# A change to a kernel

A Trainium2 kernel in raw Bass. Each change is traced through the code before it is run; then its result is given, and at the end why.

## The inputs

From the reference program:

~~~python
D_MODEL = 1024
BATCH = 1
SEQ = 512
DEPTH = 2
N_MEM = 256
HEAD_DIM = 64
ROPE_DIM = HEAD_DIM // 4
ROPE_THETA = 500000.0
RMS_EPS = 1e-6
N_TOK_HEADS = 12
N_MEM_HEADS = 4
MIX_WIDTH = (N_TOK_HEADS + N_MEM_HEADS) * HEAD_DIM
MEM_Q = N_MEM_HEADS * HEAD_DIM
D_FF = ((8 * D_MODEL // 3 + 255) // 256) * 256
Q_BLOCK = 128
DSA_KV_RANK = 128
DSA_NOPE = HEAD_DIM - ROPE_DIM
IDX_HEADS = 8
IDX_DIM = 64
DSA_TOPK_MAX = 256
DSA_COLS = [N_TOK_HEADS * HEAD_DIM, DSA_KV_RANK, ROPE_DIM,
            IDX_HEADS * IDX_DIM, IDX_DIM, IDX_HEADS, MEM_Q]
NSA_GROUPS = 2
NSA_HPG = N_TOK_HEADS // NSA_GROUPS
CMP_LEN = 32
CMP_STRIDE = 16
CMP_HIDDEN = 128
SLC_LEN = 64
SLC_TOP_MAX = 16
WIN = 512
NSA_Q_BLOCK = 64
FORCE_SCORE = 1e9
NSA_KV = NSA_GROUPS * HEAD_DIM
NSA_COLS = [N_TOK_HEADS * HEAD_DIM, NSA_KV, NSA_KV, NSA_KV, NSA_KV, NSA_KV, NSA_KV,
            N_TOK_HEADS * 3, MEM_Q]
N_A = (DEPTH + 1) // 2
N_B = DEPTH // 2
N_MIXERS = 2
N_GLA_LAYERS = (DEPTH + 1) // 2
def setup_inputs(seed=0):
    out = dict(first_inputs(seed))
    for name, value in second_inputs(seed + 1).items():
        if name != "x":
            out[name + "_2"] = value
    return out
def setup_inputs(seed=0):
    import zlib
    import numpy as np
    out = dict(_drawn_inputs(seed))
    spreads = {}
    factors = {'mem_norm': 8.0,
     'dsa_ckv_norm': 4.453,
     'nsa_cmp_pos_k': 64.0,
     'gla_b_gate_up_2': 8.0,
     'swa_sinks_2': 8.0,
     'ffn_norm': 3.913,
     'nsa_cmp_pos_v': 5.606,
     'nsa_cmp_k_w1': 4.038,
     'nsa_cmp_k_w2': 3.84}
    for name, (base, spread) in spreads.items():
        noise = np.random.default_rng([zlib.crc32(name.encode()), seed]).standard_normal(out[name].shape)
        drawn = base * np.exp(spread * noise) if base else spread * noise
        out[name] = __import__('jax').numpy.asarray(drawn.astype(out[name].dtype))
    for name, factor in factors.items():
        out[name] = (out[name] * factor).astype(out[name].dtype)
    return out
~~~

## The kernel

This version passes the check below. Parts that the changes do not touch are left out, as marked.

~~~python
from contextlib import ExitStack
import numpy as np
import concourse.bass as bass
from concourse import mybir
F32 = mybir.dt.float32
F32R = mybir.dt.float32r
BF16 = mybir.dt.bfloat16
I32 = mybir.dt.int32
ALU = mybir.AluOpType
ACT = mybir.ActivationFunctionType
AX = mybir.AxisListType
P = 128
SEQ, D, N_MEM, DEPTH = 512, 1024, 256, 2
KT = D // P
TT = SEQ // P
HD, ROPE = 64, 16
TOK_HEADS, MEM_HEADS = 12, 4
RANK, IDX_HEADS, IDX_DIM, TOPK = 128, 8, 64, 128
# ... lines 19 to 27 left out
EPS = 1e-6
# ... lines 29 to 33 left out
GAINS = ["attn0", "attn1", "ffn0", "ffn1", "final", "mem0", "mem1", "mixpre0", "mixpre1", "mixpost0",
         "mixpost1", "mlppre0", "mlppre1", "mlppost0", "mlppost1", "swa_b_out", "swa_b_q"]
EXTRA = ["ckv", "gla_b0", "gla_b1", "gla_b2", "gla_b3", "gla_n0", "gla_n1", "swa_bk", "swa_bv"]
N_COLS = len(GAINS) * KT + len(EXTRA)
# ... lines 38 to 40 left out
              ("split", 1), ("split", 2), ("gate", 7), ("norm", 3), ("split", 3)]
GLA_QK = ["gk0", "gk1", "gq0", "gq1", "gk2", "gk3", "gq2", "gq3"]
# ... lines 43 to 50 stand in the diff
            jobs += [("ks", 1), ("kc", 1), ("vc", 1), ("kw", 1), ("q1.0", 1), ("rope.ks", 0), ("q1.1", 1), ("cmp_hk", 0), ("rope.kw", 0)]
            jobs += [("q1.2", 1), ("cmp_hv", 0), ("q1.3", 1), ("cmp_k", 0), ("cmp_v", 0), ("rope.q1.0", 0), ("q1.4", 1), ("rope.q1.1", 0)]
            jobs += [("q1.5", 1), ("rope.q1.2", 0), ("vsw.a", 0), ("rope.q1.3", 0), ("vsw.b", 2), ("rope.q1.4", 0), ("gates", 1), ("rope.q1.5", 0)]
            jobs += [("qmem1.0", 1), ("gatesT", 0), ("qmem1.1", 1)]
        jobs += [(f"cat{l}.{j}", 0) for j in range(KT)]
        jobs += [(f"wo{l}.{j}", 1) for j in range(KT)]
        jobs += [(f"up{l}.{j}", 1) for j in range(2 * FT)]
        jobs += [(f"down{l}.{j}", 3) for j in range(KT)]
    jobs += [(name, 1) for name in ["glr"] + GLA_QK]
    for h in range(4):
        jobs += [(f"gv{h}.a", 0), (f"gv{h}.b", 2)]
# ... lines 62 to 144 left out
def program(nc, A):
    with ExitStack() as ctx:
        def sb(name, shape, dt=F32, where=ctx):
            return where.enter_context(nc.sbuf_tensor(name, shape, dt))
        def sem(name):
            return ctx.enter_context(nc.semaphore(name))
        with ExitStack() as s:
            mem_hi1 = sb("mem_hi1", [P, KT, N_MEM], F32R, s)
            mem_lo1 = sb("mem_lo1", [P, KT, N_MEM], F32R, s)
            memx = sb("memx", [P, KT, N_MEM], where=s)
            mem_hi = [sb("mem_hi0", [P, KT, N_MEM], F32R, s), mem_hi1]
            mem_lo = [sb("mem_lo0", [P, KT, N_MEM], F32R, s), mem_lo1]
        with ExitStack() as s:
            q0 = sb("q0", [P, 8, SEQ], where=s)
            q_dsa = sb("q_dsa", [P, TOK_HEADS, SEQ], F32R, s)
            k_dsa = [sb(f"k_dsa_{part}", [P, SEQ], F32R, s) for part in ("hi", "lo")]
            dsa_v = sb("dsa_v", [P, TT, HD], where=s)
            dsa_mask = sb("dsa_mask", [P, TT, SEQ], BF16, s)
            qmem0 = sb("qmem0", [P, 2, SEQ], where=s)
# ... lines 164 to 168 left out
            with ExitStack() as s2:
                table_c = sb("table_c", [P, SEQ], where=s2)
                table_s = sb("table_s", [P, SEQ], where=s2)
                ckv = sb("ckv", [P, SEQ], where=s2)
                ckv_n = sb("ckv_n", [P, SEQ], where=s2)
                dsa_k = sb("dsa_k", [P, SEQ], where=s2)
                qidx = sb("qidx", [P, 4, SEQ], where=s2)
                kx = sb("kx", [P, SEQ], where=s2)
                kidx2 = sb("kidx2", [P, SEQ], where=s2)
                widx = sb("widx", [P, TT, IDX_HEADS], where=s2)
                score = [sb(f"score{qt}", [P, (qt + 1) * P], where=s2) for qt in range(1, TT)]
# ... lines 180 to 262 left out
        sq = sb("sq", [P, 2, SEQ])
        sqacc = sb("sqacc", [P, SEQ])
        diag = sb("diag", [P, SEQ])
        spare = sb("spare", [P, SEQ])
# ... lines 267 to 271 left out
        rope_c = sb("rope_c", [P, SEQ])
        rope_s = sb("rope_s", [P, SEQ])
        masks = sb("masks", [P, 2 * P + TT * 32])
        masks_b = sb("masks_b", [P, 2 * P + TT * 32], BF16)
        ident_b = sb("ident_b", [P, P], BF16)
        ones = sb("ones", [P, P])
        eps = sb("eps", [P, 1])
        cols = sb("cols", [P, N_COLS])
        w_uk = sb("w_uk", [P, P])
        w_uv = sb("w_uv", [P, HD])
        sinks = sb("sinks", [P, 16])
        nsinks = sb("nsinks", [P, 16])
# ... lines 284 to 289 left out
        mean_sq = sb("mean_sq", [P, TT])
        both_gains = sb("both_gains", [P, KT])
# ... lines 292 to 298 left out
        bank = [ctx.enter_context(nc.psum_tensor(f"bank{b}", [P, SEQ], F32)) for b in range(8)]
# ... lines 300 to 304 left out
        def index_bank(n):
            return bank[2 + n % 6]
        late_sum_bank, late_inverse_bank = bank[6], bank[7]
# ... lines 308 to 314 left out
        consts_in, mem_in, x_in = sem("consts_in"), sem("mem_in"), [sem(f"x_in{k}") for k in range(KT)]
# ... lines 316 to 322 left out
        consts_made = sem("consts_made")
        sq_done, sq_added = sem("sq_done"), sem("sq_added")
        mem_rounded, mem_split, kidx_copied, turned = sem("mem_rounded"), sem("mem_split"), sem("kidx_copied"), sem("turned")
# ... lines 326 to 331 left out
        gained_sq_done, gained_sq_added = sem("gained_sq_done"), sem("gained_sq_added")
        x_normed, m_scaled = sem("x_normed"), sem("m_scaled")
# ... lines 334 to 340 stand in the diff
        scores_ready, max_ready, probs_ready = sem("scores_ready"), sem("max_ready"), sem("probs_ready")
        transposed, pv_done, o_done = sem("transposed"), sem("pv_done"), sem("o_done")
# ... lines 343 to 359 left out
        def col(name, k=0):
            n = GAINS.index(name) * KT + k if name in GAINS else len(GAINS) * KT + EXTRA.index(name)
            return cols[:, n:n + 1]
        def wait_evacuated(eng, name, later=0):
            n = JOB[name]
            eng.wait_ge(evacuated[n % 2], n // 2 + 1 + later)
        def wait_product(eng, name, later=0):
            chunks = dict(JOBS)[name]
            if chunks:
                eng.wait_ge(chunks_used, CHUNK[name] + chunks + later)
            else:
                eng.wait_ge(small_done, SMALL[name] + 1)
        def of(name):
# ... lines 373 to 378 stand in the diff
        def rope_tile(name):
            if name == "kx":
                return kx[:, :], kx[:, :], rope_t0
            if name.startswith("qidx"):
                t = qidx[:, int(name[4]), :]
# ... lines 384 to 409 left out
        def _(sp):
            def load(t, per=0, i=0):
                if per or t >= RAW:
                    sp.wait_ge(lo_ready, t - RAW + 1 + per * i)
                src = A["weights"][t] if not per else \
# ... lines 415 to 431 left out
        def _(pool):
# ... lines 433 to 436 left out
            def rests(t, end):
                while t < end and t % RING:
                    rest(t)
                    t += 1
                loops = (end - t) // RING
                if loops:
                    with pool.Fori(0, loops) as i:
                        for u in range(RING):
                            rest(t + u, RING, i)
                for t in range(t + loops * RING, end):
                    rest(t)
            def stage(hh, kind, pair, u, i):
# ... lines 449 to 457 left out
                if kind.startswith("nsa"):
                    src = q1[rows, bass.ds(i + 3 * int(kind[3]), 1), :].rearrange("p a n -> p (a n)")
# ... lines 460 to 462 left out
                src = q[:, bass.ds(head + hh + 2 * i, 1), :].rearrange("p a n -> p (a n)")
# ... lines 464 to 467 left out
            def add_sink(kind, pair, u, i):
                head, four = heads_before(kind, u), slice(slot_of(kind, u), slot_of(kind, u) + TT)
                pool.wait_ge(sink_ready, head + 1 + 2 * i)
                nc.gpsimd.tensor_tensor(oscale[:, four], psum_p[:, four], sinkexp[:, four], ALU.add).then_inc(sum_ready, 1)
# ... lines 472 to 480 left out
            def add_normed(name):
# ... lines 482 to 485 left out
                for k in range(1, KT, 2):
                    pool.wait_ge(m_scaled, KT * b + k + 1)
                    nc.gpsimd.tensor_tensor(x[:, k, :], x[:, k, :], tmp[:, k % 2, :], ALU.add).then_inc(x_added[1], 1)
# ... lines 489 to 492 left out
            def norms(start, names):
                for name in names:
                    end = CHUNK[FIRST[name]] + AHEAD
                    rests(start, end)
# ... lines 497 to 500 left out
            def index_scores(qt, between):
                n = (qt + 1) * P
# ... lines 503 to 524 stand in the diff
                                                (STREAMS[2], "mix1.0", 26, 40, ["mlppre1"])):
                end = CHUNK[after] + AHEAD
                rests(start, end - 1)
                start = end
                def first_pair_then_all(at):
                    pool.wait_ge(q_split, first)
                    attention_begin(at)
                    rests(end - 1, end)
# ... lines 533 to 538 left out
        def _(pe):
# ... lines 540 to 563 left out
            def column_tile(name, hs=(h_hi, h_lo), n=SEQ, last=True, norm=None, cat=None):
                t = CHUNK[name]
                bank_free(JOB[name])
                chunk_ready(t)
                for k in range(0 if norm else KT):
                    if cat == "gla":
                        pe.wait_ge(go_split, k + 1)
                    elif cat:
                        wait_evacuated(pe, f"{cat}.{k}")
                    r = three(of(name)[:, 0:n], slot(t, k), (hs[0][:, k, :], hs[1][:, k, :]), k == 0, last and k == KT - 1)
                if norm:
                    r = after_norm(of(name)[:, 0:n], t, hs, norm)
                if last:
                    r.then_inc(chunks_used, 1)
            def token_tiles(name, chunks, tiles, hs=(h_hi, h_lo)):
                t = CHUNK[name]
                assert t % RING < RING - 1
                bank_free(JOB[name])
                chunk_ready(t + 1)
                for n, a in enumerate(tiles):
                    for k in range(KT):
                        w = [part[:, t % RING:t % RING + 2, k * P:(k + 1) * P] for part in (w_hi, w_lo)]
                        xs = (hs[0][:, k, a * P:(a + 1) * P], hs[1][:, k, a * P:(a + 1) * P])
                        out = of(name)[:, n * 2 * P:(n + 1) * 2 * P].rearrange("p (c n) -> p c n", c=2)
                        r = three(out, w, xs, k == 0, k == KT - 1, swap=True)
                r.then_inc(*((chunks_used, 2) if chunks else (small_done, 1)))
# ... lines 590 to 621 left out
            def sum_squares(name, n=SEQ):
                b = 9 * SUMS.index(name)
                pe.wait_ge(sq_added, b + 9)
                sum_of("memsum" if name == "mem" else f"sum.{name}", [sqacc], n, name not in GAINED and name != "mem")
# ... lines 626 to 632 stand in the diff
                by_token = {"mem": rstd_mcol, "mixpre0": mean_sq}.get(name, inv_root)
                spread(x_root_bank if name == "x" else late_inverse_bank, by_token, tiles).then_inc(late_inverse, 1)
# ... lines 635 to 637 left out
                wait_evacuated(pe, name)
                nc.tensor.matmul(of(job)[:, :], perm[:, :], rope_tile(name)[0], start=True, stop=True).then_inc(small_done, 1)
# ... lines 640 to 646 stand in the diff
                                     (kidx2 if o else kx)[o:o + HD, 0:(qt + 1) * P], start=True, stop=True).then_inc(idx_ready, 1)
            def scores(kind, pair, u, i):
# ... lines 649 to 655 left out
                if compressed(kind, u):
                    nc.tensor.matmul(out[:, 0:P], ident_b[:, :], masks_b[:, 2 * P:3 * P], start=True, stop=False)
# ... lines 658 to 785 left out
            pe.sem_inc(transposed, 2)
            pe.sem_inc(pv_done, 2)
            pe.wait_ge(consts_made, 1)
            def memory_keys(l, j):
                pe.wait_ge(mem_split, KT * (l + 1))
                column_tile(f"mk{l}.{j}", (mem_hi[l], mem_lo[l]), N_MEM)
            def around(name, middle):
                t = CHUNK[name]
                bank_free(JOB[name])
                chunk_ready(t)
                for k in range(KT):
                    if k in middle:
                        middle[k]()
                    r = three(of(name)[:, :], slot(t, k), (h_hi[:, k, :], h_lo[:, k, :]), k == 0, k == KT - 1)
                r.then_inc(chunks_used, 1)
            def turn(name):
# ... lines 802 to 829 stand in the diff
            bank_free(JOB["dsa_v"])
# ... lines 831 to 840 stand in the diff
            column_tile("q0.0")
            column_tile("q0.1")
            pe.wait_ge(idx_relu, 3 * IDX_HEADS)
            for j in range(2, 6):
                turn(f"q0.{j - 2}")
                column_tile(f"q0.{j}")
            turn("q0.4")
            around("qmem0.1", {2: lambda: turn("q0.5")})
            pe.wait_ge(roped, 11)
# ... lines 850 to 1004 left out
            for l in range(DEPTH):
                if l == 1:
# ... lines 1007 to 1016 left out
                    def banks_free():
                        for j in (KT - 2, KT - 1):
                            wait_evacuated(pe, f"sq{j}")
# ... lines 1020 to 1031 left out
        def _(act):
# ... lines 1033 to 1042 left out
            def product(name, c=None):
                n = dict(JOBS)[name]
                if n:
                    split_ahead(CHUNK[name] + n - 1)
                wait_product(act, name)
            def move(name, out, src=None, func=ACT.Copy, **how):
                product(name)
                nc.scalar.activation(out, of(name)[:, 0:SEQ] if src is None else src, func, **how).then_inc(evacuated[JOB[name] % 2], 1)
            def square(k, name, src, n=SEQ, ready=None, later=0):
# ... lines 1052 to 1058 stand in the diff
                    nc.scalar.activation(root[:, :], inv_root[:, :], ACT.Sqrt).then_inc(root_ready, 1)
                    return
                product(job)
# ... lines 1062 to 1068 left out
            def call(func):
                nc.scalar.activation(nmax[:, 8:9], eps[:, 0:1], func)
            def move_now(name, out, src=None, **how):
                wait_product(act, name)
                nc.scalar.activation(out, of(name)[:, 0:SEQ] if src is None else src, ACT.Copy, **how).then_inc(evacuated[JOB[name] % 2], 1)
# ... lines 1074 to 1086 stand in the diff
                    if h + 1 < IDX_HEADS:
                        relu(h + 1)
                    if h in between:
# ... lines 1090 to 1097 stand in the diff
                for part, hi, _ in both_heads(kind, j, tile):
                    nc.scalar.activation(hi, part, ACT.Copy).then_inc(q_rounded, 1)
# ... lines 1100 to 1102 left out
            def exponentials(kind, pair, u, i):
# ... lines 1104 to 1108 left out
                if compressed(kind, u):
                    nc.scalar.activation(prob[:, g % 2, 0:P], c_shift[:, :, :].rearrange("p a c -> p (a c)"), ACT.Exp).then_inc(probs_ready, 1)
# ... lines 1111 to 1114 left out
                if kind.startswith("swa") and u % TT == TT - 1:
                    four = slice(s4 - TT + 1, s4 + 1)
                    act.wait_ge(sink_shifted, heads_before(kind, u) + 1 + 2 * i)
                    nc.scalar.activation(sinkexp[:, four], sink_shift[:, four], ACT.Exp).then_inc(sink_ready, 1)
# ... lines 1119 to 1164 left out
            def up_relu(l, half):
                t0, n0 = CHUNK[f"mup{l}{half}.0"], JOB[f"mup{l}{half}.0"]
                c0 = 2 * FT + HALF_FT * (2 * l + half)
                def body(i, ahead):
                    for f in range(4):
# ... lines 1170 to 1172 left out
                        nc.scalar.activation(sq[:, f % 2, :], bank[(n0 + f) % 2][:, :], ACT.Relu).then_inc(relu_done, 1)
# ... lines 1174 to 1176 left out
            def down(prefix, per_tile, step, name, src):
                t0, n0 = CHUNK[f"{prefix}.0"], JOB[f"{prefix}.0"]
                def body(i, ahead):
                    for j in range(step):
                        for c in range(per_tile):
                            ahead(j * per_tile + c)
                        act.wait_ge(evacuated[(n0 + j) % 2], (n0 + j) // 2 + 1 + step // 2 * i)
                        act.wait_ge(sq_added, 9 * SUMS.index(name) + j + step * i)
# ... lines 1185 to 1189 left out
                        nc.scalar.activation(sq[:, j % 2, :], tile, ACT.Square).then_inc(sq_done, 1)
                        if name == "final":
                            act.wait_ge(gained_sq_added, j + 1 + step * i)
                            nc.scalar.activation(tmp[:, j % 2, :], tile, ACT.Square,
                                                 scale=cols[:, bass.ds(GAINS.index("final") * KT + j + step * i, 1)]).then_inc(gained_sq_done, 1)
                loop(t0, KT // step, step * per_tile, body)
            act.sem_inc(probs_ready, 2)
            act.sem_inc(probT_ready[0], 1)
            act.dma_start(cols[:, :], A["cols"]).then_inc(cols_in, 16)
            for k in range(1, KT, 2):
                act.dma_start(x[:, k, :], A["xT"][:, k, :]).then_inc(x_in[k], 16)
            act.wait_ge(consts_made, 1)
            call(ACT.Sqrt)
            def split_to(t):
                split_ahead(t - AHEAD)
            def memory_hi(l):
                for k in range(KT):
                    nc.scalar.activation(mem_hi[l][:, k, :], memx[:, k, :], ACT.Identity, scale=col(f"mem{l}", k)).then_inc(mem_rounded, 1)
            def memory_keys(l, j):
# ... lines 1209 to 1215 stand in the diff
                r.then_inc(evacuated[JOB[name] % 2], 1)
            def ckv_root():
                act.wait_ge(ckv_mean, 1)
                nc.scalar.activation(root[:, :], inv_root[:, :], ACT.Sqrt).then_inc(root_ready, 1)
            split_to(0)
            act.wait_ge(cols_in, 16)
            for k in range(KT):
# ... lines 1223 to 1272 stand in the diff
                act.wait_ge(roped, 6 + j)
                round_queries("dsa", j, q0[:, j, :])
# ... lines 1275 to 1280 left out
            move("qmem0.1", qmem0[:, 1, :], scale=SCALE)
            round_rotated0(5)
            attention_stream(act, STREAMS[0], attention_begin, pair_of_heads)
            for l in range(DEPTH):
                if l == 1:
# ... lines 1286 to 1295 left out
                    def round_rotated(j):
                        act.wait_ge(roped, 14 + j)
# ... lines 1298 to 1301 left out
                    act.wait_ge(roped, 12)
# ... lines 1303 to 1305 left out
                    act.wait_ge(roped, 13)
# ... lines 1307 to 1452 left out
        def _(dve):
            steps = [0]
            def step(ins):
                steps[0] += 1
# ... lines 1457 to 1468 stand in the diff
                    wait_product(dve, job)
                    nc.vector.tensor_tensor(inv_root[:, :], of(job)[:, 0:TT], eps_out[:, :], ALU.add).then_inc(evacuated[JOB[job] % 2], 1)
# ... lines 1471 to 1473 left out
            def roots_of_two_norms():
                dve.wait_ge(late_sum, LATE.index("mixpre0") + 1)
                step(nc.vector.tensor_scalar(mean_sq[:, :], late_sum_bank[:, 0:TT], EPS, None, ALU.add))
                step(nc.vector.reciprocal(mean_sq[:, :], mean_sq[:, :]))
                nc.vector.tensor_copy(oscale[:, 0:TT], late_sum_bank[:, 0:TT])
                nc.vector.tensor_tensor(oscale[:, TT:2 * TT], late_sum_bank[:, TT:2 * TT], mean_sq[:, :], ALU.mult).then_inc(mean_made, 1)
                dve.wait_ge(root_ready, ROOTED.index("mixpre0") + 1)
                step(nc.vector.reciprocal(oscale[:, 0:2 * TT], rinv[:, 0:2 * TT]))
                nc.vector.tensor_tensor(mean_sq[:, :], oscale[:, 0:TT], oscale[:, TT:2 * TT], ALU.mult).then_inc(inverse_ready, 1)
# ... lines 1483 to 1486 left out
            def release(job):
                dve.sem_inc(evacuated[JOB[inverse_of(job)] % 2], 1)
            def rope(name, tables=(rope_c, rope_s)):
                raw, out, t = rope_tile(name)
                wait_evacuated(dve, name)
                if ROPES.index(name):
                    dve.wait_ge(roped, ROPES.index(name))
                nc.vector.tensor_tensor(t[:, 0, :], raw, tables[0][:, :], ALU.mult).then_inc(dve_step, 1)
# ... lines 1495 to 1501 stand in the diff
                    nc.vector.tensor_tensor(t[:, 1, :], of(job)[:, :], tables[1][:, :], ALU.mult).then_inc(evacuated[JOB[job] % 2], 1)
                    dve.wait_ge(dve_step, steps[0])
                    wait_evacuated(dve, job)
                nc.vector.tensor_tensor(out, t[:, 0, :], t[:, 1, :], ALU.add).then_inc(roped, 1)
            def index_top(qt):
# ... lines 1507 to 1513 stand in the diff
                    nc.vector.tensor_scalar(dsa_mask[:, qt, 0:n], tile, -2e38, NEG, ALU.is_gt, ALU.mult).then_inc(dsa_masked, 1)
                else:
                    nc.vector.tensor_copy(dsa_mask[:, 0, 0:P], masks[:, P:2 * P]).then_inc(dsa_masked, 1)
# ... lines 1517 to 1520 left out
            def rest_of_keys(n, raw, hi, lo):
                dve.wait_ge(k_rounded, n + 1)
                nc.vector.tensor_tensor(lo, raw, hi.bitcast(F32), ALU.subtract).then_inc(k_split, 1)
# ... lines 1524 to 1527 left out
            def maximum(kind, pair, u, i):
# ... lines 1529 to 1532 left out
                if compressed(kind, u):
                    src = score_bank[bank_of(kind, u)][:, 0:P].rearrange("p (a c) -> p a c", a=TT)
                    r0 = 2 * (6 * group + u // 9)
                    nc.vector.tensor_reduce(c_max[:, :, 0], src, AX.X, ALU.max).then_inc(rawmax_ready, 1)
# ... lines 1537 to 1539 left out
                    nc.vector.tensor_tensor(c_shift[:, :, :], src, c_max[:, :, :].to_broadcast([P, TT, 32]), ALU.subtract).then_inc(max_ready, 1)
                    return
                src = score_bank[bank_of(kind, u)][:, 0:P * len(key_tiles(kind, qt, br))]
                if kind.startswith("swa"):
                    r0 = 24 + g - UNIT0["swa0"]
                    nc.vector.tensor_reduce(rawmax[:, s4:s4 + 1], src, AX.X, ALU.max, negate=True).then_inc(rawmax_ready, 1)
                    dve.wait_ge(rawmax_ready, r0 + 1 + per * i)
                    head = 8 * group + u // 4 + 2 * i
                    nc.vector.tensor_tensor(nmax[:, s4:s4 + 1], rawmax[:, s4:s4 + 1], nsinks[:, bass.ds(head, 1)], ALU.min).then_inc(max_ready, 1)
# ... lines 1549 to 1642 left out
            def inverse_late(name, out):
                dve.wait_ge(root_ready, ROOTED.index(name) + 1)
                nc.vector.reciprocal(inv_root, root).then_inc(inverse_ready, 1)
                dve.wait_ge(late_inverse, SPREAD.index(name) + 1)
                step(nc.vector.tensor_copy(out[:, :], late_inverse_bank[:, :]))
# ... lines 1648 to 1681 left out
            def down(prefix, per_tile, step_, name, dst, add):
                n0, t0 = JOB[f"{prefix}.0"], CHUNK[f"{prefix}.0"]
                zero_sum(name)
                if name == "final":
                    nc.vector.memset(spare[:, :], 0.0).then_inc(gained_sq_added, 2)
                with dve.Fori(0, KT // step_) as i:
                    for j in range(step_):
# ... lines 1689 to 1691 left out
                        ins = nc.vector.tensor_tensor(d, d, b, ALU.add) if add else nc.vector.tensor_copy(d, b)
# ... lines 1693 to 1701 left out
                        if name == "final":
                            dve.wait_ge(gained_sq_done, j + 1 + step_ * i)
                            dve.wait_ge(gained_sq_added, j + 2 + step_ * i)
                            nc.vector.tensor_tensor(spare[:, :], spare[:, :], tmp[:, j % 2, :], ALU.add).then_inc(gained_sq_added, 1)
            dve.sem_inc(o_done, 2)
            dve.sem_inc(probT_ready[1], 1)
            nc.vector.memset(ones[:, :], 1.0 / D)
            nc.vector.memset(eps[:, :], EPS).then_inc(consts_made, 1)
            zero_sum("attn0")
            for k in range(KT):
                rest_late("attn0", k)
# ... lines 1713 to 1731 stand in the diff
            def memory_lo(l):
                for k in range(KT):
                    dve.wait_ge(mem_rounded, KT * l + k + 1)
                    nc.vector.scalar_tensor_tensor(mem_lo[l][:, k, :], memx[:, k, :], col(f"mem{l}", k), mem_hi[l][:, k, :].bitcast(F32),
                                                   ALU.mult, ALU.subtract).then_inc(mem_split, 1)
            def memory_scaled(l):
                for j in range(2):
# ... lines 1739 to 1757 stand in the diff
            wait_evacuated(dve, "ckvsum")
# ... lines 1759 to 1775 stand in the diff
                    rest_of_queries("dsa", j - 1, q0[:, j - 1, :])
            rest_of_queries("dsa", 5, q0[:, 5, :])
            dve.wait_ge(roped, 11)
            attention_stream(dve, STREAMS[0], attention_begin, pair_of_heads)
            for l in range(DEPTH):
                if l == 1:
                    inverse_late("attn1", rstd_nsa)
# ... lines 1783 to 1785 left out
                    def windows(name, c):
                        wait_evacuated(dve, name)
                        for g in range(2):
                            rows = slice(HD * g, HD * g + HD)
                            for half in range(2):
# ... lines 1791 to 1794 left out
                                nc.vector.tensor_tensor(out, win, pos, ALU.add).then_inc(cmp_built, 1)
# ... lines 1796 to 1812 left out
                            rest_of_queries("nsa0", j - 1, q1r[:, (j - 1) % 2, :])
                    rest_of_queries("nsa0", 5, q1r[:, 5 % 2, :])
# ... lines 1815 to 1820 stand in the diff
                    name = f"wo{l}.{j}"
                    wait_product(dve, name)
                    nc.vector.tensor_tensor(x[:, j, :], x[:, j, :], of(name)[:, :], ALU.add).then_inc(evacuated[JOB[name] % 2], 1)
                    rest_late(f"ffn{l}", j)
                    add_square(j, f"ffn{l}")
                inverse_late(f"ffn{l}", rstd_late)
                up_gated(l)
                down(f"down{l}", 3, 4, "attn1" if l == 0 else "final", x, True)
            roots_of_two_norms()
            dve.wait_ge(late_inverse, SPREAD.index("mixpre0") + 1)
            step(nc.vector.tensor_copy(rstd_late[:, :], late_inverse_bank[:, :]))
            dve.sem_inc(inverse_ready, 1)
# ... lines 1833 to 1837 left out
            def gla_gate(h):
                dve.wait_ge(g_absed, h + 1)
                nc.vector.tensor_scalar(g_la[:, :], gate_bank[h][:, :], col(f"gla_b{h}"), 0.0, ALU.add, ALU.min).then_inc(g_cummed, 1)
# ... lines 1841 to 1847 left out
                nc.vector.tensor_tensor_scan(g_cum[:, :], g_reset[:, :], g_la[:, :], 0.0, ALU.mult, ALU.add).then_inc(g_cummed, 1)
# ... lines 1849 to 1862 left out
                    nc.vector.scalar_tensor_tensor(x[:, k, :], x[:, k, :], col("final", k), x_root_bank[:, :], ALU.mult, ALU.mult).then_inc(x_normed, 1)
# ... lines 1864 to 1870 left out
            def gla_states(h):
                for n in range(N_CHUNK - 1):
                    done = (N_CHUNK - 1) * h + n
                    dve.wait_ge(gds_ready, done + 1)
                    if n:
                        dve.wait_ge(state_made, done)
                        ins = nc.vector.scalar_tensor_tensor(state[:, h % 2, n + 1, :], state[:, h % 2, n, :], decay[:, h, n:n + 1], state_bank(n),
# ... lines 1878 to 1999 left out
def weight_stream(v):
    out = []
    w = v["dsa_w_in"][0]
    q, ckv, k_rope, q_idx, k_idx, w_idx, q_mem = np.split(w, np.cumsum([768, 128, 16, 512, 64, 8]).tolist(), 1)
    gap = np.zeros((D, HD - ROPE), w.dtype)
    kx = np.concatenate([k_idx, k_rope, gap[:, 0:16], w_idx, gap[:, 0:24]], 1)
# ... lines 2006 to 2034 left out
def shape_constants():
# ... lines 2036 to 2051 left out
    masks = np.concatenate([prev, own] + cmp_, 1).astype(np.float32)
# ... lines 2053 to 2058 left out
        for name, src in (("attn", "attn_norm"), ("ffn", "ffn_norm"), ("mem", "mem_norm"), ("mixpre", "ln_mix_pre_2"),
                          ("mixpost", "ln_mix_post_2"), ("mlppre", "ln_mlp_pre_2"), ("mlppost", "ln_mlp_post_2")):
# ... lines 2061 to 2082 left out
def build(nc, arrays):
    A = {n[3:]: nc.dram_tensor(n, a.shape, mybir.dt.from_np(a.dtype), kind="ExternalInput").ap() for n, a in arrays.items()}
    A["out"] = nc.dram_tensor("out", (KT, P, SEQ), F32, kind="ExternalOutput").ap()
# ... lines 2086 to 2094 left out
~~~

## The check

Each version is built for the chip and then run in the instruction-level simulator with its race detector on. The run must end, and the outputs must be finite and agree with the reference within bounds. A version can fail by a data race, a semaphore race, a deadlock, NaN or inf, wrong values, a read of memory that it has not written, or a refusal by the build. The simulator fills memory that was never written with NaN and refuses most reads of bytes that still belong to an earlier tile.

## Change 1, to the kernel above

~~~diff
--- before.py
+++ after.py
@@ -43,8 +43,8 @@
 def inverse_of(job):
     return job.replace("sum", "inv")
 def plan():
-    jobs = [("kx", 1)] + [(f"qidx{j}", 1) for j in range(4)] + [("widxT", 0), ("ckv", 1), ("ckvsum", 0), ("mk0.0", 1), ("ckvinv", 0)]
-    jobs += [("qmem0.0", 1), ("dsa_k", 0), ("dsa_v", 0), ("mk0.1", 1), ("mv0", 2), ("mk1.0", 1), ("mk1.1", 1), ("mv1", 2)]
+    jobs = [("kx", 1)] + [(f"qidx{j}", 1) for j in range(4)] + [("widxT", 0), ("ckv", 1), ("mk0.0", 1), ("ckvsum", 0), ("qmem0.0", 1)]
+    jobs += [("mk0.1", 1), ("ckvinv", 0), ("mv0", 2), ("dsa_k", 0), ("dsa_v", 0), ("mk1.0", 1), ("mk1.1", 1), ("mv1", 2)]
     jobs += [(f"q0.{j}", 1) for j in range(6)] + [("qmem0.1", 1)]
     for l in range(DEPTH):
         if l == 1:
@@ -334,7 +334,7 @@
         x_added = [sem("x_added_even"), sem("x_added_odd")]
         ckv_normed, roped = sem("ckv_normed"), sem("roped")
         idx_ready, idx_relu, idx_weighed = sem("idx_ready"), sem("idx_relu"), sem("idx_weighed")
-        idx_added, idx_chain = sem("idx_added"), sem("idx_chain")
+        idx_added, idx_chain, idx_summed = sem("idx_added"), sem("idx_chain"), sem("idx_summed")
         dsa_masked = sem("dsa_masked")
         q_staged, pos0_staged = sem("q_staged"), sem("pos0_staged")
         q_rounded, q_split, k_rounded, k_split = sem("q_rounded"), sem("q_split"), sem("k_rounded"), sem("k_split")
@@ -373,6 +373,12 @@
             return bank[JOB[name] % 2]
         ROPES = ["kx"] + [f"qidx{j}" for j in range(4)] + [f"q0.{j}" for j in range(6)] + \
                 ["ks", "kw"] + [f"q1.{j}" for j in range(6)]
+        def square_of(name, k, n):
+            if name == "attn0":
+                return bank[2 + k % 2][:, :]
+            return bank[4 + k % 2][:, 0:n] if name == "mem" else sq[:, k % 2, 0:n]
+        def sum_tile(name):
+            return spare if name == "mem" else sqacc
         TURNED = ROPES[0:11]
         def turned_bank(name):
             return bank[2 + (int(name[3]) if name.startswith("q0.") else TURNED.index(name) % 4)]
@@ -503,22 +509,20 @@
                 tile = score[qt - 1][:, :]
                 nc.gpsimd.memset(tile[:, 0:qt * P], 0.0).then_inc(idx_chain, 1)
                 nc.gpsimd.tensor_copy(tile[:, qt * P:n], masks[:, P:2 * P]).then_inc(idx_chain, 1)
-                pool.wait_ge(idx_chain, 2 * qt)
+                pool.wait_ge(idx_chain, 2 * (qt - 1))
                 for h in range(IDX_HEADS):
-                    c = (qt - 1) * IDX_HEADS + h
+                    c = (qt - 2) * IDX_HEADS + h
                     if h in between:
                         rest(between[h])
                     pool.wait_ge(idx_weighed, c + 1)
                     if h:
                         pool.wait_ge(idx_added, c)
                     nc.gpsimd.tensor_tensor(tile, tile, weighed[c % 2][:, 0:n], ALU.add).then_inc(idx_added, 1)
-            rests(0, 8)
+            rests(0, 11)
             pool.wait_ge(consts_made, 2)
-            index_scores(1, {})
-            rests(8, 10)
-            index_scores(2, {3: 10})
+            index_scores(2, {})
             rests(11, 13)
-            index_scores(3, {2: 13, 5: 14})
+            index_scores(3, {3: 13, 6: 14})
             start = 15
             for passes, after, first, heads, names in ((STREAMS[0], "wo0.0", 2, 12, []),
                                                 (STREAMS[1], "wo1.0", 14, 24, ["mlppre0", "mixpre1"]),
@@ -626,7 +630,7 @@
             def sum_late(name, tiles=TT):
                 pe.wait_ge(sq_added, 9 * (SUMS.index(name) + 1))
                 for a in range(tiles):
-                    r = nc.tensor.matmul(late_sum_bank[:, a:a + 1], sqacc[:, a * P:(a + 1) * P], ones[:, 0:1], start=True, stop=True)
+                    r = nc.tensor.matmul(late_sum_bank[:, a:a + 1], sum_tile(name)[:, a * P:(a + 1) * P], ones[:, 0:1], start=True, stop=True)
                 r.then_inc(late_sum, 1)
             def inverse_late(name, tiles=TT):
                 pe.wait_ge(inverse_ready, INVERSES.index(f"inv.{name}") + 1)
@@ -640,7 +644,9 @@
             def index_scores(qt):
                 for h in range(IDX_HEADS):
                     n = (qt - 1) * IDX_HEADS + h
-                    if n >= 6:
+                    if 6 <= n < 14:
+                        pe.wait_ge(idx_summed, n - 5)
+                    elif n >= 14:
                         pe.wait_ge(idx_relu, n - 5)
                     o = HD * (h % 2)
                     nc.tensor.matmul(index_bank(n)[:, 0:(qt + 1) * P], qidx[o:o + HD, h // 2, qt * P:(qt + 1) * P],
@@ -802,28 +808,33 @@
                 wait_evacuated(pe, name)
                 nc.tensor.matmul(turned_bank(name)[:, :], perm[:, :], rope_tile(name)[0], start=True, stop=True).then_inc(turned, 1)
             column_tile("kx", norm="attn0")
-            around("qidx0", {6: lambda: sum_late("attn0")})
-            around("qidx1", {3: lambda: inverse_late("attn0")})
+            column_tile("qidx0")
+            around("qidx1", {2: lambda: sum_late("attn0")})
+            inverse_late("attn0")
             pe.wait_ge(consts_made, 2)
             turn("kx")
             turn("qidx0")
-            column_tile("qidx2")
+            around("qidx2", {3: lambda: sum_late("mem", 2)})
             turn("qidx1")
-            around("qidx3", {3: lambda: sum_late("mem", 2)})
+            around("qidx3", {6: lambda: inverse_late("mem", 2)})
             turn("qidx2")
             pe.wait_ge(roped, 1)
             to_tokens("widx", kx)
-            inverse_late("mem", N_MEM // P)
             turn("qidx3")
-            column_tile("ckv")
-            pe.wait_ge(roped, 5)
-            pe.wait_ge(kidx_copied, 1)
-            index_scores(1)
+            def first_index_scores():
+                pe.wait_ge(roped, 5)
+                pe.wait_ge(kidx_copied, 1)
+                index_scores(1)
+            around("ckv", {3: first_index_scores})
+            memory_keys(0, 0)
             wait_evacuated(pe, "ckv")
             sum_of("ckvsum", [ckv_n], inverse=False)
-            memory_keys(0, 0)
+            column_tile("qmem0.0")
+            index_scores(2)
+            memory_keys(0, 1)
             inverse_roots("ckvsum")
-            column_tile("qmem0.0")
+            token_tiles("mv0", 2, range(2), (mem_hi[0], mem_lo[0]))
+            index_scores(3)
             bank_free(JOB["dsa_k"])
             pe.wait_ge(ckv_normed, 1)
             nc.tensor.matmul(of("dsa_k")[:, :], w_uk[:, :], ckv_n[:, :], start=True, stop=True).then_inc(small_done, 1)
@@ -831,10 +842,6 @@
             for a in range(TT):
                 r = nc.tensor.matmul(of("dsa_v")[:, a * HD:(a + 1) * HD], ckv_n[:, a * P:(a + 1) * P], w_uv[:, :], start=True, stop=True)
             r.then_inc(small_done, 1)
-            index_scores(2)
-            memory_keys(0, 1)
-            token_tiles("mv0", 2, range(2), (mem_hi[0], mem_lo[0]))
-            index_scores(3)
             for j in range(2):
                 memory_keys(1, j)
             token_tiles("mv1", 2, range(2), (mem_hi[1], mem_lo[1]))
@@ -1052,7 +1059,7 @@
                 b = 9 * SUMS.index(name)
                 if b or k >= 2:
                     act.wait_ge(sq_added, b + k if k >= 2 else b)
-                nc.scalar.activation(sq[:, k % 2, 0:n], src, ACT.Square).then_inc(sq_done, 1)
+                nc.scalar.activation(square_of(name, k, n), src, ACT.Square).then_inc(sq_done, 1)
             def deviation(job, n=SEQ, scale=1.0):
                 if job[4:] in ROOTED:
                     wait_evacuated(act, job)
@@ -1074,13 +1081,18 @@
             def root_late(name, n=TT):
                 act.wait_ge(late_sum, LATE.index(name) + 1)
                 nc.scalar.activation(root[:, 0:n], late_sum_bank[:, 0:n], ACT.Sqrt, bias=eps[:, 0:1]).then_inc(root_ready, 1)
+            def first_index_logits():
+                for h in range(IDX_HEADS):
+                    act.wait_ge(idx_ready, h + 1)
+                    logits = index_bank(h)[:, 0:2 * P]
+                    nc.scalar.activation(logits, logits, ACT.Relu).then_inc(idx_relu, 1)
             def index_logits(qt, between):
                 n_ = (qt + 1) * P
                 def relu(h):
                     n = (qt - 1) * IDX_HEADS + h
                     act.wait_ge(idx_ready, n + 1)
-                    if n >= 2:
-                        act.wait_ge(idx_weighed, n - 1)
+                    if n >= IDX_HEADS + 2:
+                        act.wait_ge(idx_weighed, n - IDX_HEADS - 1)
                     nc.scalar.activation(relu_l[:, n % 2, 0:n_], index_bank(n)[:, 0:n_], ACT.Relu).then_inc(idx_relu, 1)
                 relu(0)
                 for h in range(IDX_HEADS):
@@ -1090,8 +1102,8 @@
                         between[h]()
                     n = (qt - 1) * IDX_HEADS + h
                     act.wait_ge(idx_relu, n + 1)
-                    if n >= 2:
-                        act.wait_ge(idx_added, n - 1)
+                    if n >= IDX_HEADS + 2:
+                        act.wait_ge(idx_added, n - IDX_HEADS - 1)
                     nc.scalar.activation(weighed[n % 2][:, 0:n_], relu_l[:, n % 2, 0:n_], ACT.Identity,
                                          scale=widx[:, qt, h:h + 1]).then_inc(idx_weighed, 1)
             def round_queries(kind, j, tile):
@@ -1209,7 +1221,7 @@
                 move_now(f"mk{l}.{j}", k_mem[:, l, j, :], of(f"mk{l}.{j}")[:, 0:N_MEM])
             def memory_values(l):
                 name = f"mv{l}"
-                product(name)
+                wait_product(act, name)
                 act.wait_ge(inverse_ready, INVERSES.index("inv.mem") + 1)
                 for n in range(2):
                     r = nc.scalar.activation(v_mem[:, l, n, :], of(name)[:, n * 2 * P:(n + 1) * 2 * P], ACT.Identity, scale=rstd_mcol[:, n:n + 1])
@@ -1223,50 +1235,54 @@
                 act.wait_ge(x_in[k], 16)
                 nc.scalar.activation(h_hi[:, k, :], x[:, k, :], ACT.Identity, scale=col("attn0", k)).then_inc(gain_rounded, 1)
             split_to(1)
+            split_to(2)
             for k in range(KT):
                 square(k, "attn0", x[:, k, :])
-            split_to(2)
             move_now("kx", kx[:, :])
+            act.wait_ge(mem_in, 16)
+            for k in range(2):
+                square(k, "mem", memx[:, k, :], N_MEM)
+            move_now("qidx0", qidx[:, 0, :])
             root_late("attn0")
             split_to(3)
-            move_now("qidx0", qidx[:, 0, :])
-            act.wait_ge(mem_in, 16)
-            for k in range(KT):
+            for k in range(2, KT):
                 square(k, "mem", memx[:, k, :], N_MEM)
-                if k == 1:
-                    split_to(4)
             move_now("qidx1", qidx[:, 1, :])
+            split_to(4)
             memory_hi(0)
             split_to(5)
+            root_late("mem", 2)
             move_now("qidx2", qidx[:, 2, :])
-            root_late("mem", 2)
             act.wait_ge(roped, 1)
             nc.scalar.activation(kidx2[HD:P, :], kx[0:HD, :], ACT.Copy).then_inc(kidx_copied, 1)
             split_to(6)
+            memory_hi(1)
             move_now("qidx3", qidx[:, 3, :])
-            memory_hi(1)
-            split_to(7)
             move_now("widxT", widx[:, :, :], of("widxT")[:, :].rearrange("p (a n) -> p a n", a=TT)[:, :, 96:96 + IDX_HEADS],
                      scale=IDX_HEADS ** -0.5 * IDX_DIM ** -0.5)
+            split_to(7)
+            first_index_logits()
             wait_product(act, "ckv")
             nc.scalar.activation(ckv[:, :], of("ckv")[:, :], ACT.Copy).then_inc(act_step, 1)
             nc.scalar.activation(ckv_n[:, :], of("ckv")[:, :], ACT.Square).then_inc(evacuated[JOB["ckv"] % 2], 1)
-            wait_evacuated(act, "widxT")
-            index_logits(1, {3: ckv_root, 4: lambda: memory_keys(0, 0)})
-            split_to(9)
+            split_to(8)
+            memory_keys(0, 0)
+            split_to(10)
             move_now("qmem0.0", qmem0[:, 0, :], scale=SCALE)
-            move_now("dsa_k", dsa_k[:, :])
+            index_logits(2, {5: ckv_root, 7: lambda: memory_keys(0, 1)})
+            call(ACT.Exp)
+            split_to(12)
+            memory_values(0)
+            def move_key():
+                move_now("dsa_k", dsa_k[:, :])
+            def move_value():
+                move_now("dsa_v", dsa_v[:, :, :], of("dsa_v")[:, 0:TT * HD].rearrange("p (a n) -> p a n", a=TT))
+            index_logits(3, {2: lambda: split_to(13), 4: lambda: split_to(14), 5: move_key, 6: move_value, 7: lambda: memory_keys(1, 0)})
             wait_evacuated(act, "dsa_k")
             for o in (0, HD):
                 nc.scalar.activation(dsa_k[o:o + ROPE, :], kx[HD:HD + ROPE, :], ACT.Copy).then_inc(act_step, 1)
-            move_now("dsa_v", dsa_v[:, :, :], of("dsa_v")[:, 0:TT * HD].rearrange("p (a n) -> p a n", a=TT))
             act.wait_ge(act_step, 3)
             nc.scalar.activation(k_dsa[0][:, :], dsa_k[:, :], ACT.Copy).then_inc(k_rounded, 1)
-            index_logits(2, {2: lambda: split_to(10)})
-            memory_keys(0, 1)
-            split_to(12)
-            memory_values(0)
-            index_logits(3, {1: lambda: split_to(13), 4: lambda: split_to(14), 6: lambda: memory_keys(1, 0)})
             memory_keys(1, 1)
             memory_values(1)
             def round_rotated0(j):
@@ -1457,12 +1473,13 @@
                 ins.then_inc(dve_step, 1)
                 dve.wait_ge(dve_step, steps[0])
             def zero_sum(name):
-                nc.vector.memset(sqacc[:, :], 0.0).then_inc(sq_added, 1)
+                nc.vector.memset(sum_tile(name)[:, :], 0.0).then_inc(sq_added, 1)
             def add_square(k, name, n=SEQ, per=0, i=0):
                 b = SUMS.index(name)
                 dve.wait_ge(sq_done, KT * b + k + 1 + per * i)
                 dve.wait_ge(sq_added, 9 * b + k + 1 + per * i)
-                nc.vector.tensor_tensor(sqacc[:, 0:n], sqacc[:, 0:n], sq[:, k % 2, 0:n], ALU.add).then_inc(sq_added, 1)
+                acc = sum_tile(name)[:, 0:n]
+                nc.vector.tensor_tensor(acc, acc, square_of(name, k, n), ALU.add).then_inc(sq_added, 1)
             def roots_on_diagonal(job, n=SEQ):
                 a = n // P
                 if job[4:] in ROOTED:
@@ -1495,7 +1512,9 @@
                 steps[0] += 1
                 if name in TURNED:
                     dve.wait_ge(turned, TURNED.index(name) + 1)
-                    step(nc.vector.tensor_tensor(t[:, 1, :], turned_bank(name)[:, :], tables[1][:, :], ALU.mult))
+                    step(nc.vector.tensor_tensor(turned_bank(name)[:, :], turned_bank(name)[:, :], tables[1][:, :], ALU.mult))
+                    nc.vector.tensor_tensor(out, t[:, 0, :], turned_bank(name)[:, :], ALU.add).then_inc(roped, 1)
+                    return
                 else:
                     job = f"rope.{name}"
                     wait_product(dve, job)
@@ -1507,7 +1526,8 @@
                 n = (qt + 1) * P
                 if qt:
                     tile = score[qt - 1][:, :]
-                    dve.wait_ge(idx_added, qt * IDX_HEADS)
+                    if qt > 1:
+                        dve.wait_ge(idx_added, (qt - 1) * IDX_HEADS)
                     for _ in range(TOPK // 8):
                         step(nc.vector.max(top8[:, :], tile))
                         step(nc.vector.match_replace(tile, top8[:, :], tile, -3e38))
@@ -1713,19 +1733,19 @@
             for k in range(KT):
                 add_square(k, "attn0")
             dve.wait_ge(consts_in, 128)
-            of_final, of_next = (slice(GAINS.index(n) * KT, (GAINS.index(n) + 1) * KT) for n in ("final", "mixpre0"))
-            nc.vector.tensor_tensor(both_gains[:, :], cols[:, of_final], cols[:, of_next], ALU.mult)
             nc.vector.tensor_copy(ident_b[:, :], ident[:, :])
-            nc.vector.tensor_copy(masks_b[:, :], masks[:, :])
-            nc.vector.tensor_scalar(nsinks[:, :], sinks[:, :], -1.0, None, ALU.mult).then_inc(consts_made, 1)
+            nc.vector.tensor_copy(masks_b[:, :], masks[:, :]).then_inc(consts_made, 1)
             index_top(0)
+            zero_sum("mem")
+            for k in range(KT):
+                add_square(k, "mem", N_MEM)
             dve.wait_ge(root_ready, ROOTED.index("attn0") + 1)
+            step(nc.vector.tensor_scalar(mean_sq[:, :], late_sum_bank[:, 0:TT], EPS, None, ALU.add))
             nc.vector.reciprocal(inv_root, root).then_inc(inverse_ready, 1)
             tables = table_c, table_s
             dve.wait_ge(late_inverse, SPREAD.index("attn0") + 1)
-            for table, rope_ in ((table_c, rope_c), (table_s, rope_s)):
-                nc.vector.tensor_tensor(table[:, :], rope_[:, :], late_inverse_bank[:, :], ALU.mult)
-            step(nc.vector.tensor_scalar(mean_sq[:, :], late_sum_bank[:, 0:TT], EPS, None, ALU.add))
+            nc.vector.tensor_tensor(table_c[:, :], rope_c[:, :], late_inverse_bank[:, :], ALU.mult)
+            step(nc.vector.tensor_tensor(table_s[:, :], rope_s[:, :], late_inverse_bank[:, :], ALU.mult))
             rope("kx", tables)
             nc.vector.tensor_scalar(eps_x[:, :], mean_sq[:, :], EPS, None, ALU.mult)
             nc.vector.tensor_copy(rstd_dsa[:, :], late_inverse_bank[:, :])
@@ -1739,19 +1759,26 @@
                     wait_evacuated(dve, f"mk{l}.{j}")
                 nc.vector.tensor_tensor(k_mem[:, l, :, :], k_mem[:, l, :, :], rstd_mem[:, :].unsqueeze(1).to_broadcast([P, 2, N_MEM]),
                                         ALU.mult).then_inc(mem_scaled, 1)
-            zero_sum("mem")
-            for k in range(KT):
-                add_square(k, "mem", N_MEM)
+            def index_sums():
+                tile = score[0][:, :]
+                for h in range(IDX_HEADS):
+                    dve.wait_ge(idx_relu, h + 1)
+                    step(nc.vector.scalar_tensor_tensor(tile, index_bank(h)[:, 0:2 * P], widx[:, 1, h:h + 1], tile, ALU.mult, ALU.add))
+                    dve.sem_inc(idx_summed, 1)
             rope("qidx0", tables)
+            memory_lo(0)
             rope("qidx1", tables)
             dve.wait_ge(root_ready, ROOTED.index("mem") + 1)
             nc.vector.reciprocal(rstd_mcol[:, :], root[:, 0:2]).then_inc(inverse_ready, 1)
-            memory_lo(0)
+            nc.vector.memset(score[0][:, 0:P], 0.0)
+            step(nc.vector.tensor_copy(score[0][:, P:2 * P], masks[:, P:2 * P]))
             rope("qidx2", tables)
             dve.wait_ge(late_inverse, SPREAD.index("mem") + 1)
             nc.vector.tensor_copy(rstd_mem[:, :], late_inverse_bank[:, 0:N_MEM])
             rope("qidx3", tables)
-            memory_lo(1)
+            wait_evacuated(dve, "widxT")
+            index_sums()
+            index_top(1)
             wait_product(dve, "ckvsum")
             nc.vector.scalar_tensor_tensor(inv_root[:, :], of("ckvsum")[:, 0:TT], float(D // RANK), eps_x[:, :], ALU.mult, ALU.add).then_inc(
                 evacuated[JOB["ckvsum"] % 2], 1)
@@ -1759,17 +1786,17 @@
             dve.sem_inc(ckv_mean, 1)
             dve.wait_ge(root_ready, ROOTED.index("ckv") + 1)
             nc.vector.reciprocal(inv_root, root).then_inc(inverse_ready, 1)
+            memory_lo(1)
             wait_product(dve, "ckvinv")
             nc.vector.scalar_tensor_tensor(ckv_n[:, :], ckv[:, :], col("ckv"), of("ckvinv")[:, :], ALU.mult, ALU.mult).then_inc(
                 evacuated[JOB["ckvinv"] % 2], 1)
             wait_evacuated(dve, "ckvinv")
             dve.sem_inc(ckv_normed, 1)
-            index_top(1)
-            rest_of_keys(0, dsa_k[:, :], k_dsa[0][:, :], k_dsa[1][:, :])
             index_top(2)
             memory_scaled(0)
+            rest_of_keys(0, dsa_k[:, :], k_dsa[0][:, :], k_dsa[1][:, :])
+            index_top(3)
             memory_scaled(1)
-            index_top(3)
             for j in range(6):
                 rope(f"q0.{j}", tables)
                 if j:
@@ -1815,6 +1842,10 @@
                     wait_evacuated(dve, "gatesT")
                     dve.wait_ge(roped, len(ROPES))
                     attention_stream(dve, STREAMS[1], attention_begin, pair_of_heads)
+                if l == 0:
+                    of_final, of_next = (slice(GAINS.index(n) * KT, (GAINS.index(n) + 1) * KT) for n in ("final", "mixpre0"))
+                    nc.vector.tensor_tensor(both_gains[:, :], cols[:, of_final], cols[:, of_next], ALU.mult)
+                    nc.vector.tensor_scalar(nsinks[:, :], sinks[:, :], -1.0, None, ALU.mult)
                 concat(f"cat{l}", l)
                 zero_sum(f"ffn{l}")
                 for j in range(KT):
~~~

### Trace

1. Hunks in order.
- `plan()`: "ckvsum", "ckvinv", "dsa_k" and "dsa_v" move later among the jobs, changing the bank parity of some jobs.
- New semaphore `idx_summed`.
- New `square_of`: attn0 uses banks 2/3, mem uses banks 4/5. New `sum_tile`: mem uses `spare`.
- Pool drops query tile 1, rebases its counts, and does `rests(0, 11)`.
- PE: `sum_late` operand, `index_scores` waits, start-up order.
- ACT: square target, `first_index_logits` (Relu in place in PSUM), rebased logits waits, `memory_values` without `split_ahead`, new order.
- DVE: accumulators, in-place product in `turned_bank`, `index_top` counts, `index_sums`, new order, `both_gains` and `nsinks` moved to l == 0.

2. Job numbers: kx 0, qidx0..3 1-4, widxT 5, ckv 6, mk0.0 7, ckvsum 8, qmem0.0 9, mk0.1 10, ckvinv 11, mv0 12, dsa_k 13, dsa_v 14, mk1.0 15, mk1.1 16, mv1 17. PE issues ckv, mk0.0, ckvsum, qmem0.0, mk0.1, ckvinv, mv0, dsa_k, dsa_v, mk1.0: the same order. The chunks stay ckv 5, mk0.0 6, qmem0.0 7, mk0.1 8, mv0 9-10, mk1 11-12, mv1 13-14, so the weight stream and the `t % RING` assertion are unaffected. The small jobs keep their order.

3. Can `evacuated` be met by a wrong increment? Even jobs after ckv: ckvsum (DVE), mk0.1 (ACT), mv0, dsa_v. Odd: mk0.0, qmem0.0, ckvinv (DVE), dsa_k. `bank_free` before each job holds the next product until the same-parity predecessor is evacuated, and each evacuator waits for its product. The increments are serial.

4. Squares. For attn0, k=2 waits `sq_added` 2 (memset 1, add of k=0 gives 2), so bank 2 is free. For mem b=9: k=0,1 wait 9; k=2 waits 11, which is memset 10 plus the first add; k=7 waits 16. The adds end at 18. Each add has one PSUM input and one SBUF input, which is legal, and the ACT writes are fp32. Turn banks are kx 2, qidx0 3, qidx1 4, qidx2 5, qidx3 2. PE passed `sq_added` 9 before turning kx, and 18 (inside qidx2) before turning qidx1 into bank 4. No overlap.

5. Does mem's sum in bank 6 overwrite attn0's before DVE reads it for `mean_sq`? DVE now finishes the mem adds first, so `sq_added` 18 alone would not protect it. The order on DVE is `step(...mean_sq...late_sum_bank...)` and then `reciprocal(...).then_inc(inverse_ready, 1)`. PE waits for that in `inverse_late("attn0")` before `around("qidx2", {3: sum_late("mem", 2)})`. ACT's read is covered by `root_ready`, on which DVE waited. Closed.

6. Is the start cyclic? ACT squares attn0, moves kx, squares mem 0 and 1, moves qidx0, then does `root_late("attn0")`, which needs PE's sum in qidx1, which needs `sq_added` 9. ACT then squares mem 2..7, DVE adds them and produces the inverse. ACT does not wait for that inverse. `memory_hi(0)` follows `move_now("qidx1")`; DVE needs it after rope qidx0, and PE turns qidx1 without needing `memory_lo`. `inverse_late("mem")` in qidx3 waits for DVE after rope qidx1, whose turn is already issued. DVE copied bank 7 to `rstd_dsa` before that increment. No cycle.

7. Rope: `step(...turned_bank...)` waits for both `dve_step` increments, then the sum reads SBUF t and PSUM: one PSUM tensor each time. `roped` now marks the last bank read. PE waits `roped` 1 before turning qidx3 into bank 2, and `roped` 5 before index scores. The turns of q0.j use the distinct banks 2..7 after `idx_relu` 24.

8. First index scores: n=0..5 go to banks 2..7, n=6 to bank 2, n=7 to bank 3. Bank 6's mem root read and bank 7's `rstd_mem` copy precede rope qidx3, hence `roped` 5. n=6 waits `idx_summed` 1; n=7 waits 2. ACT Relu h waits `idx_ready` h+1 and DVE waits `idx_relu` h+1, so a bank has one engine at a time. n=8 (bank 4) waits 3, whose last user was n=2; n=13 (bank 3) waits 8, last user n=7; n=14 (bank 4) waits `idx_relu` 9, last user n=8. Every count matches. The ckv accumulation around them sits in bank 0.

9. `index_sums`: score[0] is filled by memset and a stepped copy; `wait_evacuated(dve, "widxT")` covers the scale; each sum is stepped before the next and before `sem_inc`. PSUM input, SBUF accumulator and SBUF scalar are legal on DVE. The sum keeps head order.

10. Later logits: n=8,9 start with no buffer wait. n=10 waits `idx_weighed` 1 and `idx_added` 1, both for n=8. Pool uses c=n-8, the same parity, and waits `idx_weighed` c+1. `idx_chain` waits 2 and 4; `index_top(2)` waits 8 and `index_top(3)` 16. ACT dropped its own widxT wait, but it waits `idx_relu` 9, an increment of a later ACT instruction; the Trainium skill gives ACT a strict FIFO queue. Closed.

11. Weight splits. `rests(0, 11)` needs ACT's chunk 10; `split_to(10)` precedes `index_logits(2)`. RING is left out; with 3 slots, chunk 10 needs chunk 7 used, and PE reaches qmem0.0 without the later ACT work. `split_to(8)` would need chunk 5, already used. For tile 3, Pool rests 13 at h=3 after adding c=8..10; ACT splits 13 at h=2 and needs only `idx_added` 8 there. ACT splits 14 at h=4, before Pool asks at h=6. `memory_values(1)` no longer splits ahead; the q0 moves' `product`, if they use `move`, does; the split counter is not printed.

12. The ckv chain: `ckv_root` at h=5 needs DVE after `index_top(1)`, which needs no Pool work. PE's mk0.1 needs ckvsum evacuated by DVE, which comes before. `inverse_roots` needs `root_ready` from h=5. `memory_values(0)` needs mv0, freed by mk0.1's evacuation at h=7. `move_key` at h=5 of tile 3 needs `index_scores(3)`, whose last wait is `idx_relu` 18, met by relu(1), and `ckv_normed`, issued by DVE before `index_top(2)`. mk1.0 at h=7 needs dsa_k evacuated at h=5 and `mem_split` 16, from `memory_lo(1)` before `ckv_normed`. DVE's `rest_of_keys` waits for ACT after logits 3, which needs no later DVE work.

13. Address reuse: memory tiles share space with q0 and q_dsa, a 40 KiB region. q0 is written only after mv1 on PE, and `memory_lo(1)` is done before mk1. mem sums in `spare` are read by PE before any printed reuse; aliases of `rope_t0`, `relu_l` and `weighed` are left out.

14. `consts_made` still totals 2, now on `masks_b`, after `ident_b` in the same queue. `nsinks` and `both_gains` are written after attention stream 0; the printed `nsinks` reader is the swa maximum, much later. `call(ACT.Exp)` follows the last early Sqrt.

15. No fault is found. The riskiest access is DVE's late read of bank 6 for `mean_sq`; PE's `inverse_late("attn0")` ahead of `sum_late("mem", 2)` closes it. Remaining doubt lies in the unprinted ring sizes and aliases. The forecast is that the version passes.

Verdict before the run: it passes the check (chance of passing: 82 in 100).

### Result

The version passed the check. It also gave the right result on a Trainium2 chip.

## Why change 1 passed

A near version failed with a data race:

~~~text
PsumBankConflict: PSUM bank conflict (core 0): DVE READ(bank5) and the earlier Activation WRITE(bank5) both use PSUM bank 5, partitions 0-31, and nothing orders them: the earlier instruction is Activation instruction #28 and engine DVE is only synchronized with Activation instructions through #27.
Prior Instruction I-9134 : ACT Activation wait:S[sq_added]>=9 out=[dt.float32@bank5_set+256:[[512, 128], [1, 256]]] in=[dt.float32@memx_set+256:[[2048, 128], [1, 256]], 0, 1, 0] func=ActivationFunctionType.Square  update:S[sq_done]++1
[cut]
~~~

From that version to this one:

~~~diff
--- before.py
+++ after.py
@@ -377,5 +377,5 @@
             if name == "attn0":
                 return bank[2 + k % 2][:, :]
-            return bank[5][:, k % 2 * n:k % 2 * n + n] if name == "mem" else sq[:, k % 2, 0:n]
+            return bank[4 + k % 2][:, 0:n] if name == "mem" else sq[:, k % 2, 0:n]
         def sum_tile(name):
             return spare if name == "mem" else sqacc
@@ -1741,10 +1741,10 @@
                 add_square(k, "mem", N_MEM)
             dve.wait_ge(root_ready, ROOTED.index("attn0") + 1)
+            step(nc.vector.tensor_scalar(mean_sq[:, :], late_sum_bank[:, 0:TT], EPS, None, ALU.add))
             nc.vector.reciprocal(inv_root, root).then_inc(inverse_ready, 1)
             tables = table_c, table_s
             dve.wait_ge(late_inverse, SPREAD.index("attn0") + 1)
-            for table, rope_ in ((table_c, rope_c), (table_s, rope_s)):
-                nc.vector.tensor_tensor(table[:, :], rope_[:, :], late_inverse_bank[:, :], ALU.mult)
-            step(nc.vector.tensor_scalar(mean_sq[:, :], late_sum_bank[:, 0:TT], EPS, None, ALU.add))
+            nc.vector.tensor_tensor(table_c[:, :], rope_c[:, :], late_inverse_bank[:, :], ALU.mult)
+            step(nc.vector.tensor_tensor(table_s[:, :], rope_s[:, :], late_inverse_bank[:, :], ALU.mult))
             rope("kx", tables)
             nc.vector.tensor_scalar(eps_x[:, :], mean_sq[:, :], EPS, None, ALU.mult)
~~~

ACT squares one tile while DVE adds the one before. For "mem", squares k=0 and k=1 both wait only for `sq_added` 9, so ACT's k=1 write may run during DVE's read of k=0. What keeps them apart is `bank[4 + k % 2][:, 0:n]`: neighbouring squares lie in different banks. Square k=2 returns to bank 4 only at `sq_added` 11, after the first add.

The near version put both in `bank[5]`, at columns `k % 2 * n`. Its message shows this: the write at `bank5_set+256`, waiting `S[sq_added]>=9`, is square k=1. DVE is synchronized through #27, likely square k=0, whose add is the reader. The columns are disjoint but the bank is shared. The deciding rule is in the message and in the Trainium skill's PSUM page: two engines may not use one bank and quadrant at once, whatever the bytes.

The second hunk guards bank 6. DVE reads `late_sum_bank` into `mean_sq` before the increment of `inverse_ready` that PE awaits ahead of `sum_late("mem", 2)`. In the near version the read came after that increment, so nothing printed held PE's mem sum back until it was done. That pair is not run: the checker stopped at bank 5.

The trace in hindsight. The forecast was right. Step 4 decided the near fault's place: its counts (k=0 and 1 wait 9, k=2 waits 11, k=7 waits 16) are correct with banks 4 and 5, though it never says that k=0 and k=1 would collide in one bank. Step 5 gave the exact reason for the moved `mean_sq` read, and step 15 named it riskiest. Recounted: the counts hold, except those that step 11 builds on its guess of 3 ring slots. With 3 slots, by that step's own rule, chunk 14 would need chunk 11 used. Chunk 11 is mk1.0, whose bank is freed only when ACT moves dsa_k at h=5, after `split_to(14)` at h=4. That would be a deadlock, so the pass speaks against 3 slots; `RING` itself is not printed. Step 11 left the split counter open, and step 13 left the aliases of `rope_t0`, `relu_l` and `weighed` open. The simulator reported no fault from them, and the separate chip run gave the right result.

To carry over. When a ping-pong buffer moves from SBUF into PSUM, give each half its own bank, because disjoint columns of one bank still collide. When a later sum reuses a result bank, check that its last reader comes before the increment that admits the next writer.
